# A change to a kernel

A Trainium2 kernel in raw Bass. Each change is traced through the code before it is run; then its result is given, and at the end why.

## The inputs

From the reference program:

~~~python
D_MODEL = 1024
BATCH = 1
SEQ = 256
DEPTH = 1
HEAD_DIM = 64
HEADS_PER_GROUP = 8
ATTN_GROUPS = ((128, 1), (512, 4), (2048, 16))
N_GROUPS = len(ATTN_GROUPS)
N_ATTN_HEADS = N_GROUPS * HEADS_PER_GROUP
ATTN_WIDTH = HEADS_PER_GROUP * HEAD_DIM
QKV_WIDTH = N_GROUPS * 3 * ATTN_WIDTH
BLOCK = 128
POOL_WINDOWS = (2, 4, 8, 16)
POOL_GROUPS = len(POOL_WINDOWS)
POOL_WIDTH = D_MODEL // 2
PGW = POOL_WIDTH // POOL_GROUPS
NUM_BUCKETS = 32
MAX_DISTANCE = 2048
EPS = 1e-6
SPLIT_SIZES = (QKV_WIDTH, ATTN_WIDTH, POOL_WIDTH, POOL_WIDTH, D_MODEL, D_MODEL)
SPLIT_POINTS = (QKV_WIDTH,
                QKV_WIDTH + ATTN_WIDTH,
                QKV_WIDTH + ATTN_WIDTH + POOL_WIDTH,
                QKV_WIDTH + ATTN_WIDTH + 2 * POOL_WIDTH,
                QKV_WIDTH + ATTN_WIDTH + 2 * POOL_WIDTH + D_MODEL)
IN_WIDTH = QKV_WIDTH + ATTN_WIDTH + 2 * POOL_WIDTH + 2 * D_MODEL
DEPTH_2 = 2
GRID_W = 64
CTX_LEN = 256
MIX_HALF = D_MODEL // 2
RET_HEADS = 4
def setup_inputs(seed=0):
    out = dict(first_inputs(seed))
    for name, value in second_inputs(seed + 1).items():
        if name != "x":
            out[name + "_2"] = value
    return out
def setup_inputs(seed=0):
    import zlib
    import numpy as np
    out = dict(_drawn_inputs(seed))
    spreads = {}
    factors = {'norm_g': 3.026,
     'b_ada': 8.0,
     'ev_gla_gk_b_2': 8.0,
     'ev_gla_norm_g_2': 28.425,
     'od_sink_2': 35.451}
    for name, (base, spread) in spreads.items():
        noise = np.random.default_rng([zlib.crc32(name.encode()), seed]).standard_normal(out[name].shape)
        drawn = base * np.exp(spread * noise) if base else spread * noise
        out[name] = __import__('jax').numpy.asarray(drawn.astype(out[name].dtype))
    for name, factor in factors.items():
        out[name] = (out[name] * factor).astype(out[name].dtype)
    return out
~~~

## The kernel

This version passes the check below. Parts that the changes do not touch are left out, as marked.

~~~python
import math
from contextlib import ExitStack
import numpy as np
import concourse.bass as bass
from concourse import mybir
P = 128
D = 1024
KT = D // P
S = 256
NT = S // P
HEADS, HD, GROUPS = 8, 64, 3
DILS = (1, 4, 16)
# ... lines 13 to 15 left out
RH, DK, DV = 4, 64, 128
RANK, TAU = 16, 16.0
CH = 64
QH, KVH, AHD = 16, 4, 64
ALPHA = (2.0 * 2) ** 0.25
EPS_RMS, EPS_LN = 1e-6, 1e-5
NEG = -1e30
UC = 256
W_IN, EV_IN = 8192, 3104
HI, LO, LEAD, GSP, GSA, GSB = 4, 6, 3, 8, 3, 2
# ... lines 26 to 33 left out
def constants():
    p = np.arange(P)
    parts, at, n = [], {}, 0
# ... lines 37 to 42 left out
        at[name] = (n, a.shape[1])
# ... lines 44 to 83 left out
class Count:
# ... lines 85 to 89 left out
    def at(self, back=0):
        return self.n - back
def build(nc, a, out, cst, at, keep, scratch):
# ... lines 93 to 95 left out
    with ctx:
        sems = {}
        def sem(name):
            if name not in sems:
                sems[name] = ctx.enter_context(nc.semaphore(name))
            return sems[name]
# ... lines 102 to 118 left out
        stat = sb("stat", [P, 64])
# ... lines 120 to 123 left out
        bank = [ctx.enter_context(nc.psum_tensor(f"bank{i}", [P, 512], f32)) for i in range(8)]
# ... lines 125 to 127 left out
        ident, anti = const("ident"), const("anti")
        xres = sb("xres", [P, NT, D])
# ... lines 130 to 179 left out
        T = 2 * S
# ... lines 181 to 209 left out
        with ExitStack() as e:
            Y = sb("Y", [P, 4, D], where=e)
            bns = sb("bns", [P, 4, 4, 6], where=e)
            bna = sb("bna", [P, 4, 8], where=e)
            with ExitStack() as e2:
# ... lines 215 to 220 left out
                gtmp = sb("gtmp", [P, T], where=e2)
            grow = {2: grow_ev[:, 0:1, :], 3: grow_ev[:, 1:2, :], 4: Y[:, 2:4, :], 5: Y[:, 0:2, :], 6: Y[:, 2:4, :]}
# ... lines 223 to 232 left out
            o_hi, o_lo = [flat(a_hi)[:, i * 2048:(i + 1) * 2048].rearrange("p (k n) -> p k n", k=KT) for i in range(2)]
# ... lines 234 to 238 left out
        R = [cres[:, i, :] for i in range(2)] + [xres[:, i, :] for i in range(2)]
# ... lines 240 to 246 left out
        def split_pair(u, n=KT * UC):
            return whi[u % HI][:, 0:n], wlo[u % LO][:, 0:n]
# ... lines 249 to 251 left out
        def add(w, c0, cols, banks, kt=KT, k0=0):
# ... lines 253 to 268 left out
        U_EV = len(units)
# ... lines 270 to 282 left out
        U_QKV = len(units)
# ... lines 284 to 288 left out
        U_OD = len(units)
        for c0 in range(0, D, UC):
            add(a["od_w_out_2"][0], c0, UC, 1)
        U_M1 = len(units)
# ... lines 293 to 297 left out
        before = [0]
# ... lines 299 to 333 left out
                   6: (before[U_EV + 12], before[U_EV + 12] + 1)}
        KV_OUT = 10
        U_Q = 88
        LOOP_Q = [[0, 1], [2, 3], [], [4, 5], [6, 7], [], [], []]
        LN_CALL = [0, 2, 4, 5]
        LN_T0 = [24, 32, 40, 48, 56]
# ... lines 340 to 346 stand in the diff
        def at_(v, r, per):
            return v if r is None else v + r * per
        PAIR0, PAIR1 = before[U_EV + 4], before[U_EVO]
        seen, slot = [0] * 4, []
        for t in range(before[-1]):
            i = t % 2 if 24 <= t < 32 else (t - before[U_QKV + 2]) % 2 if before[U_QKV + 2] <= t < before[U_OD] else t % 2 if PAIR0 <= t < PAIR1 and PAIR0 % 2 == 0 else t % 4 if t < PAIR0 else (t - PAIR1) % 4
            slot.append((i, seen[i]))
            seen[i] += 1
        def bk(t):
            return slot[t][0]
        def nth(t):
            return slot[t][1]
        def taken(eng, b):
            eng.wait_ge(free[bk(b)], nth(b) + 1)
        def normalised(eng, call, i):
            eng.wait_ge(ln_odd if i % 2 else ln_even, call + 1)
# ... lines 363 to 365 left out
        load_w, load_k, load_c, load_i, load_v, load_x, load_f = sem("load_w"), sem("load_k"), sem("load_c"), sem("load_i"), sem("load_v"), sem("load_x"), sem("load_f")
        raw_full = [sem(f"raw_full{i}") for i in range(LO)]
        graw_full = [sem(f"graw_full{i}") for i in range(GSA + GSB)]
        pre_full = [sem(f"pre_full{i}") for i in range(GSP)]
        sum_step, pattern = sem("sum_step"), sem("pattern")
        gemv_done, gemv_row, aff_done = sem("gemv_done"), sem("gemv_row"), sem("aff_done")
        hi_done, lo_done, tile_done = sem("hi_done"), sem("lo_done"), sem("tile_done")
        free = [sem(f"bank_free{i}") for i in range(4)]
        vsum, red_done, mod_done = sem("vsum"), sem("red_done"), sem("mod_done")
        filled = sem("filled")
        tr_full, tr_tmp, tr_hi, tr_lo = sem("tr_full"), sem("tr_tmp"), sem("tr_hi"), sem("tr_lo")
        vchain = sem("vector_chain")
        vec_t, vec_c, cvec_done = sem("vec_t"), sem("vec_c"), sem("cvec_done")
        line_mm, line_done, line_out, strip_full = sem("line_mm"), sem("line_done"), sem("line_out"), [sem("strip_full0"), sem("strip_full1")]
        sq_sum, root, x_scaled = sem("sq_sum"), sem("root"), sem("x_scaled")
        mz_part = sem("mz_part")
        pool_mm, pool_ev, mz_tmp = sem("pool_mm"), sem("pool_ev"), sem("mz_tmp")
        at_s, at_mx, at_p, at_t, at_pt, at_pv, at_z = [sem(n) for n in ("at_s", "at_mx", "at_p", "at_t", "at_pt", "at_pv", "at_z")]
        merged, merged_hi, merged_lo = sem("merged"), sem("merged_hi"), sem("merged_lo")
        za_t, at_high, at_low = sem("za_t"), sem("at_high"), sem("at_low")
        rowb, rowb_done = sem("rowb"), sem("rowb_done")
        x_new = sem("x_new")
        load_ctx, load_gk, load_th, load_ln, load_cr = [sem(n) for n in ("load_ctx", "load_gk", "load_th", "load_ln", "load_cr")]
        z_mm, la_done, lg_done = sem("z_mm"), sem("la_done"), sem("lg_done")
        bc_mm, ex_done, qk_done, kt_mm, kir_done, kv_mm, kv_done, s_mm, sc_done, sp_done, o_mm, ss_done, gy_done = \
            [sem(n) for n in ("bc_mm", "ex_done", "qk_done", "kt_mm", "kir_done", "kv_mm", "kv_done", "s_mm",
                              "sc_done", "sp_done", "o_mm", "ss_done", "gy_done")]
        achain, y_scaled = sem("act_chain"), sem("y_scaled")
        q_wide, k_wide, zeroed = sem("q_wide"), sem("k_wide"), sem("zeroed")
        ey_t, ey_hi, ey_lo = sem("ey_t"), sem("ey_hi"), sem("ey_lo")
        ln_var, ln_root, ln_inv, ln_even, ln_odd = [sem(n) for n in ("ln_var", "ln_root", "ln_inv", "ln_even", "ln_odd")]
        sq_done, hid_hi, hid_lo = sem("sq_done"), sem("hid_hi"), sem("hid_lo")
        out_done = sem("out_done")
        load_sk, kq_t, kq_hi, kq_ev, vhi_done = [sem(n) for n in ("load_sk", "kq_t", "kq_hi", "kq_ev", "vhi_done")]
        wa_s, wa_max, wa_exp, wa_rc, wa_n, wa_t, wa_hi, wa_lo, wa_pv, wa_oh, wa_o = [
            sem(n) for n in ("wa_s", "wa_max", "wa_exp", "wa_rc", "wa_n", "wa_t", "wa_hi", "wa_lo", "wa_pv", "wa_oh", "wa_o")]
        wa_sx = sem("wa_sx")
        PAIRS, L_BANK, TQ_BANK = QH // 2 * NT, ((4, 5), (2, 3)), (6, 7, 0, 1)
        def pair(n):
            return n // 4, (n // 2) % 2, 4 * (n // 4) + 2 * (n % 2)
        anti_done = sem("anti_done")
        parts = nc.dram_tensor("distance_parts", [HEADS, 2 * GROUPS * 384], f32r).ap()
# ... lines 408 to 433 left out
        def _(sp_):
# ... lines 435 to 437 left out
            def load(u):
                src, kt, cols, _ = units[u]
# ... lines 440 to 452 left out
            for d in range(2):
                cs = slice(d * RH * DK, (d + 1) * RH * DK)
# ... lines 455 to 557 left out
        def _(pe):
            def col_unit(u, hi, lo, T, b, part=(0, 9)):
                _, kt, cols, banks = units[u]
                wh, wl = [w.rearrange("p (k n) -> p k n", k=kt) for w in split_pair(u, kt * cols)]
                pe.wait_ge(lo_done, u + 1)
                per = 512 // T
# ... lines 564 to 574 left out
            def row_unit(u, hi, lo, tiles, b):
                _, kt, cols, banks = units[u]
                wh, wl = [w.rearrange("p (k n) -> p k n", k=kt) for w in split_pair(u, kt * cols)]
# ... lines 578 to 589 left out
            def col_half(u, c0, hi, lo, b, part=(0, 1), t0=None):
                wh, wl = [w.rearrange("p (k n) -> p k n", k=KT) for w in split_pair(u)]
# ... lines 592 to 603 left out
            def row_half(u, s, hi, lo, part=(0, 1), ready=None):
                b = place[u, s]
                wh, wl = [w.rearrange("p (k n) -> p k n", k=KT) for w in split_pair(u)]
                pe.wait_ge(lo_done, u + 1)
                pe.wait_ge(free[bk(b)], nth(b))
                for n in part:
                    o, ms = bank[bk(b)][:, n * UC:(n + 1) * UC], slice((2 * s + n) * P, (2 * s + n + 1) * P)
# ... lines 611 to 624 left out
            def turn_half(call, tiles):
                for i in tiles:
                    normalised(pe, call, i)
                turn_rows(Y[:, tiles[0]:tiles[0] + 2, :])
# ... lines 629 to 733 left out
            wh, wl = [w.rearrange("p (k n) -> p k n", k=KT) for w in split_pair(0)]
            for k in range(KT):
                pe.wait_ge(tr_lo, k + 1)
                for m in range(NT):
                    ms = slice(m * P, (m + 1) * P)
                    for j, (w, x) in enumerate(((wh, h_hi), (wl, h_hi), (wh, h_lo))):
                        mm = nc.tensor.matmul(bank[0][:, m * UC:(m + 1) * UC], x[:, k, ms], w[:, k, :],
                                              skip_group_check=True, start=(k == 0 and j == 0 and m == 0),
# ... lines 742 to 874 left out
            def low_rank(s):
                b = place[U_EV, s]
                wh, wl = [w.rearrange("p (k n) -> p k n", k=KT) for w in split_pair(U_EV, KT * 2 * RANK)]
# ... lines 878 to 1022 left out
            def evo_tile(j, ks):
                u, b = U_EVO + j, place[U_EVO + j, 0]
                wh, wl = [w.rearrange("p (k n) -> p k n", k=KT) for w in split_pair(u)]
                pe.wait_ge(lo_done, u + 1)
                for n in range(2):
                    for k in ks:
                        for i, (w, x) in enumerate(((wh, a_hi), (wh, a_lo), (wl, a_hi))):
                            mm = nc.tensor.matmul(bank[bk(b)][:, n * UC:(n + 1) * UC], x[:, k, n * P:(n + 1) * P], w[:, k, :],
                                                  start=(n == 0 and k == 4 and i == 0), stop=(k == 3 and i == 2),
                                                  skip_group_check=True)
                if 3 in ks:
                    mm.then_inc(tile_done, 1)
# ... lines 1035 to 1082 left out
            def mlp(u0, hi, lo, Tn, mh, ml, hid0, vecs, js, r, hid=None):
                def at(v, per):
                    return v + r * per
                per, tiles = 8 * Tn // 256, Tn // P
                ht = 4 * Tn // 256
                for j in js:
                    u, b = u0 + j, before[u0 + j]
                    wh, wl = [w.rearrange("p (k n) -> p k n", k=KT) for w in split_pair(u + 8 * r)]
# ... lines 1091 to 1096 stand in the diff
                            pe.wait_ge(free[bk(bt)], at(nth(bt), per // 4))
                        w = 512 // per_bank
                        o = bank[bk(bt)][:, (n % per_bank) * w:(n % per_bank + 1) * w]
                        if u + 8 * r == len(units) - 1 and n == 1:
                            o = bank[6][:, 0:w]
                        for k in range(KT):
                            if j == 4 and n == 0:
                                pe.wait_ge(hid_lo, at(hid0 + (hid[k] if hid else k * ht // KT + 1), ht))
                            if j < 4:
                                trio = [(wh[:, k, n * P:(n + 1) * P], hi[:, k, 0:Tn]), (wl[:, k, n * P:(n + 1) * P], hi[:, k, 0:Tn]),
                                        (wh[:, k, n * P:(n + 1) * P], lo[:, k, 0:Tn])]
                            else:
                                trio = [(mh[:, k, n * P:(n + 1) * P], wh[:, k, :]), (mh[:, k, n * P:(n + 1) * P], wl[:, k, :]),
                                        (ml[:, k, n * P:(n + 1) * P], wh[:, k, :])]
                            for i, (x, y) in enumerate(trio):
                                mm = nc.tensor.matmul(o, x, y, start=(k == 0 and i == 0), stop=(k == KT - 1 and i == 2))
                        if u + 8 * r == len(units) - 1:
                            mm.then_inc(last_half if n else tile_done, 1)
                        elif n % per_bank == per_bank - 1:
                            mm.then_inc(tile_done, 1)
                    if vecs and j in (2, 5):
                        loop_reduce(j, at)
            def loop_reduce(j, at):
                pe.wait_ge(vsum, at(8 * (j // 3 + 1), 16))
                pe.wait_ge(mod_done, at(22 + j // 3, 2))
# ... lines 1122 to 1125 left out
            M0_ARGS = (U_M0, a_hi, a_lo, T, m_hi, m_lo, 0, True)
            col_half(U_M0, 0, a_hi, a_lo, place[U_M0, 0], t0=LN_T0[0])
            col_half(U_M0 + 1, 0, a_hi, a_lo, place[U_M0 + 1, 0], part=(0,))
            turn_half(1, (2, 3))
            col_half(U_M0 + 1, 0, a_hi, a_lo, place[U_M0 + 1, 0], part=(1,))
            col_half(U_M0 + 2, 0, a_hi, a_lo, place[U_M0 + 2, 0])
            col_half(U_M0, S, a_hi, a_lo, place[U_M0, 1], t0=LN_T0[1])
            gate_rows((M0C + 40, M0 + 40), ROW_BANKS[4])
# ... lines 1134 to 1141 stand in the diff
            row_half(U_LAST, 0, m_hi, m_lo, ready=(hid_lo, lambda k: 24 + k + 1))
            row_half(U_LAST + 1, 0, m_hi, m_lo)
            loop_reduce(5, lambda v, per: v + 3 * per)
            row_half(U_LAST + 2, 0, m_hi, m_lo)
            row_half(U_LAST + 3, 0, m_hi, m_lo)
            second_half(U_LAST, 2, m_hi, m_lo, len(vblocks))
            def transpose_q(j):
                taken(pe, before[U_QKV + 2 + j])
# ... lines 1150 to 1155 left out
            def window_logits(n):
# ... lines 1157 to 1165 left out
                for e in range(2):
# ... lines 1167 to 1169 left out
                    nc.tensor.matmul(o[:, cut:cut + P], eye_r[:, :], edge_r[:, qt * P:(qt + 1) * P],
                                     start=False, stop=True, skip_group_check=True).then_inc(wa_s, 1)
# ... lines 1172 to 1218 left out
            for n in range(PAIRS + 4):
                if n < PAIRS:
                    window_logits(n)
                if n == 0:
                    row_unit(U_QKV + 5, a_hi, a_lo, range(NT, TILES), before[U_QKV + 5])
# ... lines 1224 to 1226 left out
                    pe.wait_ge(wa_exp, 2 * PAIRS)
                    gate_rows((M1 + 16,), ROW_BANKS[5])
                if n >= 4:
                    window_values(n - 4)
                if 2 <= n < PAIRS + 2:
# ... lines 1232 to 1241 stand in the diff
            for r in (1, 2, 3):
                mlp(*M1_ARGS, range(8), r)
        @block_.scalar
        def _(act):
            def split_hi(u):
                if u >= len(units):
                    return
                _, kt, cols, _b = units[u]
                act.wait_ge(raw_full[u % LO], 16 * (u // LO + 1))
                if u >= HI:
                    act.wait_ge(tile_done, freed[u - HI])
                nc.scalar.activation(split_pair(u, kt * cols)[0], landing(u, kt * cols), ACT.Copy).then_inc(hi_done, 1)
            def take(b):
                act.wait_ge(tile_done, b + 1)
                return bank[bk(b)]
# ... lines 1257 to 1270 left out
            for m in range(NT):
                nc.scalar.activation(flat(za), xres[:, m, :], ACT.Square, accum_out=stat[:, m:m + 1]).then_inc(sq_sum, 1)
                act.wait_ge(sq_sum, m + 1)
            act.wait_ge(vec_c, 3)
            nc.scalar.activation(stat[:, 2:4], stat[:, 0:2], ACT.Sqrt, bias=stat[:, 40:41], scale=1.0 / D).then_inc(root, 1)
# ... lines 1276 to 1291 left out
            act.wait_ge(tr_full, KT)
            act.wait_ge(aff_done, 1)
            for k in range(KT):
                if k >= 4:
                    act.wait_ge(tr_lo, k - 3)
                nc.scalar.activation(tr4[k % 4], X_BANK[k][:, (k % 2) * S:(k % 2 + 1) * S], ACT.Identity,
                                     bias=mod[:, k:k + 1], scale=aff[:, 0, k:k + 1]).then_inc(tr_tmp, 1)
            split_hi(1)
            split_hi(2)
            for u in range(U_GATES):
# ... lines 1302 to 1307 left out
                src = take(b)[:, :].rearrange("p (m n) -> p m n", m=2)
# ... lines 1309 to 1336 left out
            for n, (h2, qt) in enumerate(steps):
                W = P * (qt + 1)
                for e in range(2):
# ... lines 1340 to 1343 left out
                    last = nc.scalar.activation(prob[e][:, 0:(3 - qt) * W], bank[A_BANK[e][0]][:, 0:(3 - qt) * W], ACT.Exp,
                                                bias=stat[:, c + 2:c + 3], accum_out=stat[:, c + 4:c + 5])
                    if qt:
                        last = nc.scalar.activation(prob[e][:, 2 * W:3 * W], bank[A_BANK[e][1]][:, 0:W], ACT.Exp,
                                                    bias=stat[:, c + 2:c + 3], accum_out=stat[:, c + 5:c + 6])
# ... lines 1349 to 1366 left out
            def affine_rows(t0, c0, scale, shift):
# ... lines 1368 to 1370 left out
                for k in range(KT):
# ... lines 1372 to 1374 left out
                    nc.scalar.activation(trh[k % 4], bank[4 + k // 2][:, (k % 2) * S:(k % 2 + 1) * S], ACT.Identity,
                                         bias=shift(k), scale=scale(k)).then_inc(tr_tmp, 1)
# ... lines 1377 to 1391 left out
            link = Count()
# ... lines 1393 to 1400 left out
            def queries(s):
                b = place[U_EV + 1, s]
                src = take(b)[:, :].rearrange("p (n t) -> p n t", n=2)
# ... lines 1404 to 1501 left out
            def head_roots(g):
                cs = slice(4 - 4 * g, 8 - 4 * g)
# ... lines 1504 to 1589 left out
                                         bank[((4, 5), (6, 4))[s][i]][:, :].rearrange("p (k t) -> p k t", k=2), ACT.Copy).then_inc(ey_hi, 1)
            gemv_take(20)
            gemv_take(21)
            def norm_part(call, y0, r0):
                act.wait_ge(ln_var, call + 1)
                nc.scalar.activation(bna[:, y0:y0 + 2, 2], bna[:, y0:y0 + 2, 1], ACT.Sqrt, bias=stat[:, 41:42]).then_inc(ln_root, 1)
# ... lines 1596 to 1601 stand in the diff
                affine_rows(LN_T0[call], c0, lambda k: aff[:, g, k:k + 1], lambda k: aff[:, g + 1, k:k + 1])
            def second_half(call, nxt):
                norm_part(call, 0, 0)
                split_hi(nxt)
                split_hi(nxt + 1)
                affine_half(call, 0)
                split_hi(nxt + 2)
                split_hi(nxt + 3)
                norm_part(call + 1, 2, 2)
            def hidden(bt, t, dst, src):
                act.wait_ge(tile_done, bt + 1)
                nc.scalar.activation(rel_[:, :], bank[bk(bt)][:, :], ACT.Relu).then_inc(free[bk(bt)], 1)
                act.wait_ge(sq_done, t + 1)
                nc.scalar.activation(dst, src, ACT.Copy).then_inc(hid_hi, 1)
# ... lines 1616 to 1623 left out
            act.wait_ge(res_done, 3)
            take_rows(4)
            for j in range(3):
                if j:
                    split_hi(U_M0 + j + LEAD)
                hidden_half(j, 1, 3 + j)
            split_hi(U_M0 + 3 + LEAD)
            for i in range(2):
                hidden(before[U_M0 + 3] + i, 6 + i, m_hi[:, 6 + i, :], sq_[:, :])
            for j in range(4, 8):
                split_hi(U_M0 + j + LEAD)
            def mlp(u0, Tn, mh, hid0, r, lead=8):
                def at(v, per):
                    return v + r * per
                per = 8 * Tn // 256
# ... lines 1639 to 1645 stand in the diff
                    if j == 0:
                        act.wait_ge(tile_done, at(before[u0], per))
                    for i in range(tn):
                        bt, t = before[u0 + j] + i, tn * j + i
                        act.wait_ge(tile_done, at(bt + 1, per))
# ... lines 1651 to 1656 stand in the diff
            second_half(2, U_QKV)
            def take_transposed(n):
                act.wait_ge(kq_t, n + 1)
                src = bank[4 + n if n < KVH else TQ_BANK[n - KVH]][:, :]
                if n < KVH:
                    nc.scalar.activation(k_hi[:, n, :], src, ACT.Copy).then_inc(kq_hi, 1)
                else:
                    j = n - KVH
                    for half in range(2):
                        hs = slice(64 * half, 64 * half + 64)
                        last = nc.scalar.activation(q_both[hs, 4 * j + half:4 * j + 4:2, :],
                                                    src[hs, :].rearrange("p (a b) -> p a b", a=2), ACT.Copy, scale=AHD ** -0.5)
# ... lines 1669 to 1673 left out
            src = take(b)[:, :].rearrange("p (m h n) -> p m h n", m=2, h=KVH)
# ... lines 1675 to 1677 left out
            last.then_inc(free[bk(b)], 1)
            affine_half(3, S)
            value_rows(0)
            split_hi(U_QKV + 1 + LEAD)
            value_rows(1)
            nc.scalar.activation(eye_r[:, :], ident, ACT.Copy)
            nc.scalar.activation(edge_r[:, :], const("edge"), ACT.Copy)
            for u in range(U_QKV + 2, U_OD):
                split_hi(u + LEAD)
                j = u - U_QKV
                if j == 2:
                    for n in range(KVH):
                        take_transposed(n)
# ... lines 1691 to 1696 stand in the diff
                if n >= 2:
                    act.wait_ge(wa_t, 2 * n - 2)
                for e in range(2):
                    nc.scalar.activation(prob1[2 * (n % 2) + e][:, 0:T], bank[L_BANK[n % 2][e]][:, :], ACT.Exp, bias=w[:, 1, e:e + 1],
                                         accum_out=w[:, 2, e:e + 1]).then_inc(wa_exp, 1)
                nc.scalar.activation(w[:, 4, :], w[:, 3, :], ACT.Exp).then_inc(wa_sx, 1)
# ... lines 1703 to 1723 left out
                    take_transposed(5 + n)
                if n >= 6 and n % 2 == 0:
                    window_out((n - 6) // 2)
                if n == PAIRS + 3:
                    take_rows(5)
# ... lines 1729 to 1742 stand in the diff
            def link(ins):
                ins.then_inc(vchain, 1)
                chain.up()
                dve.wait_ge(vchain, chain.at())
            def split_lo(u):
                if u >= len(units):
                    return
                _, kt, cols, _b = units[u]
                n = kt * cols
                dve.wait_ge(hi_done, u + 1)
                nc.vector.tensor_tensor(split_pair(u, n)[1], landing(u, n), bf(whi[u % HI], n), ALU.subtract).then_inc(lo_done, 1)
            def take(b):
                dve.wait_ge(tile_done, b + 1)
                return bank[bk(b)]
# ... lines 1757 to 1774 left out
            nc.vector.tensor_copy(stat[:, 42:43], stat[:, 40:41]).then_inc(vec_c, 2)
# ... lines 1776 to 1786 left out
            def first_low(k):
                dve.wait_ge(tr_hi, k + 1)
                nc.vector.tensor_tensor(h_lo[:, k, :], tr4[k % 4], h_hi[:, k, :].bitcast(f32), ALU.subtract).then_inc(tr_lo, 1)
# ... lines 1790 to 1797 left out
            for g in range(GROUPS):
                dve.wait_ge(line_mm, g + 1)
                link(nc.vector.tensor_copy(line[:, 0, g, :], LINE_BANK[g][0:HEADS, 0:384]))
                nc.vector.tensor_tensor(line[:, 1, g, :], LINE_BANK[g][0:HEADS, 0:384], line[:, 0, g, :].bitcast(f32),
                                        ALU.subtract).then_inc(line_done, 1)
# ... lines 1803 to 1934 left out
            for u in range(36, 40):
                split_lo(u + LEAD)
                b, j = before[u], u - 36
                cs = slice(j * UC, (j + 1) * UC)
                v = take(b)[:, :].rearrange("p (m n) -> p m n", m=2)
                ins = nc.vector.tensor_tensor(tmpa[:, :, cs], v, spread(grow_a[:, cs], [[0, 2], [1, UC]]), ALU.mult)
# ... lines 1941 to 1951 left out
            def keys(s):
                b = place[U_EV + 2, s]
                src = take(b)[:, :].rearrange("p (n t) -> p n t", n=2)
# ... lines 1955 to 2027 left out
            def unit_scale(g, tiles):
                cs = slice(4 - 4 * g, 8 - 4 * g)
# ... lines 2030 to 2032 left out
            def unit_norm(g):
                cs = slice(4 - 4 * g, 8 - 4 * g)
# ... lines 2035 to 2111 left out
            for s in range(2):
                for i in range(2):
                    dve.wait_ge(ey_hi, 5 + 2 * s + i)
                    cs = slice(s * S, (s + 1) * S)
# ... lines 2116 to 2131 left out
            def gated_stats(b, g, dst, j, y0, alpha=None):
                cs = slice(j * UC, (j + 1) * UC)
                take(b)
                dve.wait_ge(vchain, add_gated(b, nth(b) + 1, g, dst, cs, gtmp, alpha))
                for m in range(2):
                    last = nc.vector.bn_stats(bns[:, y0 + m, j, :], dst[:, m, cs])
                if j == 3:
                    link(last)
            def finish_norm(call, y0, r0):
                for i in range(y0, y0 + 2):
                    last = nc.vector.bn_aggr(bna[:, i, 0:2], bns[:, i, :, :])
                last.then_inc(ln_var, 1)
                dve.wait_ge(ln_root, call + 1)
                link(nc.vector.reciprocal(bna[:, y0:y0 + 2, 3], bna[:, y0:y0 + 2, 2]))
                nc.vector.scalar_tensor_tensor(out=bna[:, y0:y0 + 2, 4], in0=bna[:, y0:y0 + 2, 0], scalar=-1.0,
                                               in1=bna[:, y0:y0 + 2, 3], op0=ALU.mult, op1=ALU.mult).then_inc(ln_inv, 1)
                nc.vector.tensor_scalar(Y[:, y0, :], R[r0], bna[:, y0, 0:1], bna[:, y0, 3:4], ALU.subtract, ALU.mult)\
                    .then_inc(ln_even, 1)
# ... lines 2150 to 2159 left out
            def residual(k, i):
                dve.wait_ge(load_ln, 32 * (k + 1))
                normalised(dve, LN_CALL[k] + (i // 2 if k < 2 else 0), i)
                dst, alpha = R[i if k < 2 else i + 2], (ALPHA, 1.0)[k % 2]
                link(nc.vector.scalar_tensor_tensor(out=dst, in0=Y[:, i, :], scalar=alpha, in1=lrow[:, 0, :],
                                                    op0=ALU.mult, op1=ALU.mult))
                nc.vector.scalar_tensor_tensor(out=dst, in0=lrow[:, 1, :], scalar=alpha, in1=dst,
                                               op0=ALU.mult, op1=ALU.add).then_inc(res_done, 1)
# ... lines 2168 to 2192 left out
            def hidden(bt, t, ml, mh):
                dve.wait_ge(free[bk(bt)], nth(bt) + 1)
                if t:
                    dve.wait_ge(hid_lo, t)
                nc.vector.tensor_tensor(sq_[:, :], rel_[:, :], rel_[:, :], ALU.mult).then_inc(sq_done, 1)
                dve.wait_ge(hid_hi, t + 1)
                src = sq_[:, :] if len(ml.shape) == 2 else sq_[:, :].rearrange("p (m n) -> p m n", m=2)
                nc.vector.tensor_tensor(ml, src, mh.bitcast(f32), ALU.subtract).then_inc(hid_lo, 1)
            def hidden_half(j, s, t):
                hidden(place[U_M0 + j, s], t, *[m[:, 2 * j:2 * j + 2, s * S:(s + 1) * S] for m in (m_lo, m_hi)])
            def loop_quarters(j, at, r):
                for i in LOOP_Q[j]:
                    qq = U_Q + i
                    s_, v_ = gfull(qq)
                    dve.wait_ge(s_, at(v_, 16 * 8 // GSB))
                    for kk in range(2):
                        kt = (i % 4) * 2 + kk
                        if kt == 0:
                            nc.vector.tensor_scalar(acc[:, :], vslot(qq)[:, kk, :], cvec[:, 1, kt:kt + 1],
                                                    None, ALU.mult).then_inc(vsum, 1)
                            continue
                        dve.wait_ge(vsum, at(2 * i + kk, 16))
                        nc.vector.scalar_tensor_tensor(
                            out=acc[:, :], in0=vslot(qq)[:, kk, :], scalar=cvec[:, 1, kt:kt + 1],
                            in1=acc[:, :], op0=ALU.mult, op1=ALU.add).then_inc(vsum, 1)
            def take_loop_mod(n, at, r):
                dve.wait_ge(red_done, at(n + 1, 2))
                o = 4 * (n - 22) if r is None else r * 8 + 4 * (n - 22)
# ... lines 2221 to 2240 stand in the diff
                    nc.vector.scalar_tensor_tensor(out=xres[:, m, hs], in0=xres[:, m, hs], scalar=bna[:, m, 3:4], in1=lrow[:, 1, hs],
                                                   op0=ALU.mult, op1=ALU.add).then_inc(res_done, 1)
            def mlp(u0, Tn, mh, ml, hid0, vecs, r, lead=8, js=range(8), stats=False):
                def at(v, per):
                    return v + r * per
                per = 8 * Tn // 256
# ... lines 2247 to 2253 stand in the diff
                    if vecs:
                        loop_quarters(j, at, r)
                    if vecs and j == 6:
                        take_loop_mod(23, at, r)
                    if j == 4:
                        dve.wait_ge(res_done, RES[1] if tn == 2 else RES[3])
                        dve.wait_ge(rowb_done, 4 if tn == 2 else 6)
                    for i in range(tn):
                        bt, t = before[u0 + j] + i, tn * j + i
                        if j < 4:
                            dve.wait_ge(free[bk(bt)], at(nth(bt) + 1, per // 4))
                            if t or hid0:
                                dve.wait_ge(hid_lo, at(hid0 + t, ht))
                            nc.vector.tensor_tensor(sq_[:, :], rel_[:, :], rel_[:, :], ALU.mult).then_inc(sq_done, 1)
                            dve.wait_ge(hid_hi, at(hid0 + t + 1, ht))
# ... lines 2269 to 2274 stand in the diff
                        elif stats:
                            gated_stats(before[u0] + r * per + per // 2 + j - 4, grow[6][:, 0], xres, j - 4, 0)
                        else:
                            dve.wait_ge(tile_done, at(bt + 1, per))
                            add_gated(bt, at(nth(bt) + 1, per // 4), grow[4 if tn == 2 else 6][:, i],
                                      (cres, xres)[i] if tn == 2 else xres, slice((j - 4) * UC, (j - 3) * UC), trB[bt % 2])
            first = lambda v, per: v
# ... lines 2282 to 2299 left out
            M0_ARGS = (U_M0, T, m_hi, m_lo, 0, True)
# ... lines 2301 to 2315 left out
            def rotate(src, m, dst):
                heads = lambda v: spread(v, [[AHD, 4], [AHD // 2, 2], [1, AHD // 4]])
                q4 = AHD // 4
                cs, sn = [spread(const(n)[:, m * 2 * q4:(m + 1) * 2 * q4], [[0, 4], [q4, 2], [1, q4]]) for n in ("cos", "sin")]
# ... lines 2320 to 2327 left out
            def low_transposed(n):
                dve.wait_ge(kq_hi, n + 1)
                src = bank[4 + n if n < KVH else TQ_BANK[n - KVH]][:, :]
                if n < KVH:
                    nc.vector.tensor_tensor(k_lo[:, n, :], src, k_hi[:, n, :].bitcast(f32), ALU.subtract).then_inc(kq_ev, 1)
# ... lines 2333 to 2341 left out
            def low_values(s):
                dve.wait_ge(vhi_done, s + 1)
                b = place[U_QKV + 1, s]
                nc.vector.tensor_tensor(v_lo[:, 2 * s:2 * s + 2, :], bank[bk(b)][:, :].rearrange("p (m n) -> p m n", m=2),
                                        v_hi[:, 2 * s:2 * s + 2, :].bitcast(f32), ALU.subtract).then_inc(free[bk(b)], 1)
# ... lines 2347 to 2351 left out
            src = take(b)
# ... lines 2353 to 2359 left out
            last.then_inc(free[bk(b)], 1)
            split_lo(U_QKV + 1 + LEAD)
            low_values(1)
            dve.wait_ge(res_done, RES[2])
            def query_rows(j):
                b = before[U_QKV + 2 + j]
                src = take(b)
# ... lines 2367 to 2370 left out
                last.then_inc(free[bk(b)], 1)
# ... lines 2372 to 2383 left out
            def window_sum(n):
# ... lines 2385 to 2387 left out
                nc.vector.reciprocal(w[:, 6, :], w[:, 5, :]).then_inc(wa_rc, 1)
            def window_low(n):
                for e in range(2):
                    dve.wait_ge(wa_hi, 2 * n + e + 1)
                    nc.vector.tensor_tensor(pT_lo[:, :, 2 * (n % 2) + e, :], bank[6 + e][:, :].rearrange("p (b q) -> p b q", b=4),
                                            pT_hi[:, :, 2 * (n % 2) + e, :].bitcast(f32), ALU.subtract).then_inc(wa_lo, 1)
            def window_out(g):
                kv_, qt = g // 2, g % 2
                dve.wait_ge(wa_oh, g + 1)
                for half in range(2):
                    w = (slice(64 * half, 64 * half + 64), slice(2 * kv_, 2 * kv_ + 2), slice(qt * P, (qt + 1) * P))
                    last = nc.vector.tensor_tensor(
                        o_lo[w], bank[g % 2][0:AHD, :].rearrange("p (a b q) -> p a b q", a=2, b=2)[:, :, half, :],
                        o_hi[w].bitcast(f32), ALU.subtract)
                last.then_inc(wa_o, 1)
            dve.wait_ge(load_sk, 16)
            link(nc.vector.tensor_scalar(nsink, sink, -1.0, None, ALU.mult))
            for j in range(3):
                split_lo(U_QKV + 2 + j + LEAD)
                query_rows(j)
                if j == 0:
                    for n in range(KVH):
# ... lines 2410 to 2421 stand in the diff
                    window_sum(n - 1)
                if n in (1, 2):
                    low_transposed(5 + n)
                if n >= 6 and n % 2 == 0:
                    window_out((n - 6) // 2)
            dve.wait_ge(rowb_done, 5)
# ... lines 2428 to 2435 stand in the diff
            M1_ARGS = (U_M1, S, *half_m, 32, False)
            for r in range(3):
                mlp(*M1_ARGS, r)
            mlp(*M1_ARGS, 3, lead=8 - LEAD, stats=True)
INS = ["x", "c", "norm_g", "w_ada", "b_ada", "w_in", "pool_w", "pool_scale", "w_attn_br", "w_pool_br", "w_out",
# ... lines 2441 to 2443 left out
def kernel(**inputs):
# ... lines 2445 to 2452 left out
    table, at, keep = constants()
# ... lines 2454 to 2460 left out
~~~

## The check

Each version is built for the chip and then run in the instruction-level simulator with its race detector on. The run must end, and the outputs must be finite and agree with the reference within bounds. A version can fail by a data race, a semaphore race, a deadlock, NaN or inf, wrong values, a read of memory that it has not written, or a refusal by the build. The simulator fills memory that was never written with NaN and refuses most reads of bytes that still belong to an earlier tile. The race detector takes semaphore waits and drains, with what follows from them, as order. Queue order serves between TensorE's matmuls and transposes, except in the row-tile case below; on another engine it does not order a compute instruction's write after an earlier compute instruction's read, whatever the distance. It also counts as data races, when nothing orders them, two engines on one PSUM bank and 32-partition quadrant, reads included; two matmuls from different row tiles of one tiling mode into one bank and quadrant; and two Pool instructions in which different Q7 cores both read or both write the same 16 partitions, the cores being counted from each operand's start partition. A wait on an engine's compute instruction covers its earlier compute instructions. Most reads of SBUF or PSUM bytes last written under another tensor's name are refused, padding included.

## Change 1, to the kernel above

~~~diff
--- before.py
+++ after.py
@@ -340,7 +340,7 @@
         EV_T0 = (8, 16)
         LN_AFF = [0, 2, 4, 6, 0]
         HID_FIRST = [4, 4, 5, 5, 6, 6, 7, 8]
-        res_done, last_half = sem("res_done"), sem("last_half")
+        res_done, last_half, od_half = sem("res_done"), sem("last_half"), sem("od_half")
         RES = [0, 4, 6, 8, 12]
         ROW_BANKS = {2: (0, 1), 3: (0, 1), 4: (4, 5, 6, 7), 5: (4, 5), 6: (6, 7)}
         TILES = 4
@@ -1091,6 +1091,20 @@
                     pe.wait_ge(lo_done, u + 8 * r + 1)
                     n_out = 2 if j < 4 else tiles
                     per_bank = 512 // Tn if j < 4 else 2
+                    if j == 4 and Tn == S:
+                        pe.wait_ge(free[bk(b)], at(nth(b), per // 4))
+                        for ks in (range(6), range(6, KT)):
+                            for n in range(tiles):
+                                ms = slice(n * P, (n + 1) * P)
+                                for k in ks:
+                                    if n == 0:
+                                        pe.wait_ge(hid_lo, at(hid0 + k * ht // KT + 1, ht))
+                                    for i, (x, y) in enumerate(((mh[:, k, ms], wh[:, k, :]), (mh[:, k, ms], wl[:, k, :]),
+                                                                (ml[:, k, ms], wh[:, k, :]))):
+                                        mm = nc.tensor.matmul(bank[bk(b)][:, n * UC:(n + 1) * UC], x, y, skip_group_check=True,
+                                                              start=(n + k + i == 0), stop=(k == KT - 1 and i == 2))
+                        mm.then_inc(tile_done, 1)
+                        continue
                     for n in range(n_out):
                         bt = b + n // per_bank
                         if n % per_bank == 0:
@@ -1134,8 +1148,9 @@
             col_half(U_M0 + 1, S, a_hi, a_lo, place[U_M0 + 1, 1])
             col_half(U_M0 + 2, S, a_hi, a_lo, place[U_M0 + 2, 1])
             pe.wait_ge(rowb_done, 4)
+            mlp(*M0_ARGS, (3,), 0)
             loop_reduce(2, lambda v, per: v)
-            mlp(*M0_ARGS, range(3, 8), 0, hid=HID_FIRST)
+            mlp(*M0_ARGS, range(4, 8), 0, hid=HID_FIRST)
             for r in (1, 2):
                 mlp(*M0_ARGS, range(8), r)
             mlp(*M0_ARGS, range(4), 3)
@@ -1232,10 +1247,26 @@
                     window_turn(n - 2)
             gate_rows((M1 + 40,), ROW_BANKS[6])
             pe.wait_ge(wa_o, PAIRS // 2)
-            for u in range(U_OD, U_M1):
+            for u in range(U_OD, U_M1 - 1):
                 row_unit(u, o_hi, o_lo, range(NT), before[u])
+            wh, wl = [w.rearrange("p (k n) -> p k n", k=KT) for w in split_pair(U_M1 - 1)]
+            b = before[U_M1 - 1]
+            pe.wait_ge(lo_done, U_M1)
+            pe.wait_ge(free[bk(b)], nth(b))
             pe.wait_ge(rowb_done, 6)
-            turn_half(4, (0, 1))
+            for m, o in enumerate((bank[7], bank[bk(b)])):
+                for k in range(KT):
+                    for j, (w, x) in enumerate(((wh, o_hi), (wh, o_lo), (wl, o_hi))):
+                        mm = nc.tensor.matmul(o[:, 0:UC], x[:, k, m * P:(m + 1) * P], w[:, k, :],
+                                              start=(k == 0 and j == 0), stop=(k == KT - 1 and j == 2))
+                mm.then_inc(tile_done if m else od_half, 1)
+            for m in range(NT):
+                normalised(pe, 4, m)
+                for k in range(KT):
+                    mm = nc.tensor.transpose(bank[4 + k // 2][:, (k % 2) * S + m * P:(k % 2) * S + (m + 1) * P],
+                                             Y[:, m, k * P:(k + 1) * P], ident)
+                    if m:
+                        mm.then_inc(tr_full, 1)
             col_half(U_M1, 0, a_hi, a_lo, before[U_M1], t0=LN_T0[4])
             M1_ARGS = (U_M1, a_hi, a_lo, S, *half_m, 32, False)
             mlp(*M1_ARGS, range(1, 8), 0)
@@ -1596,6 +1627,10 @@
                 act.wait_ge(ln_inv, call + 1)
                 nc.scalar.activation(Y[:, y0 + 1, :], R[r0 + 1], ACT.Identity, bias=bna[:, y0 + 1, 4:5],
                                      scale=bna[:, y0 + 1, 3:4]).then_inc(ln_odd, 1)
+            def tile_roots(after):
+                for m in range(NT):
+                    act.wait_ge(ln_var, after + m + 1)
+                    nc.scalar.activation(bna[:, m:m + 1, 2], bna[:, m:m + 1, 1], ACT.Sqrt, bias=stat[:, 41:42]).then_inc(ln_root, 1)
             def affine_half(call, c0):
                 g = LN_AFF[call]
                 act.wait_ge(aff_done, 3 + LN_CALL.index(call - call % 2))
@@ -1639,7 +1674,7 @@
                 ht = 4 * Tn // 256
                 for j in range(8):
                     tn = Tn // 256
-                    if j < lead:
+                    if j < lead and (j >= 4 or tn == 2):
                         split_hi(u0 + 8 * r + j + LEAD)
                     if j >= 4:
                         continue
@@ -1651,6 +1686,8 @@
                         nc.scalar.activation(rel_[:, :], bank[bk(bt)][:, :], ACT.Relu).then_inc(free[bk(bt)], 1)
                         act.wait_ge(sq_done, at(hid0 + t + 1, ht))
                         nc.scalar.activation(flat(mh)[:, 512 * t:512 * t + 512], sq_[:, :], ACT.Copy).then_inc(hid_hi, 1)
+                    if j < lead and tn == 1:
+                        split_hi(u0 + 8 * r + j + LEAD)
             for r in (1, 2):
                 mlp(U_M0, T, m_hi, 0, r)
             mlp(U_M0, T, m_hi, 0, 3, lead=5)
@@ -1691,6 +1728,7 @@
                 elif j < 5:
                     take_transposed(KVH + j - 3)
             act.wait_ge(load_sk, 16)
+            nc.scalar.activation(stat[:, 61:62], stat[:, 41:42], ACT.Exp)
             def window_exp(n):
                 h0, w = pair(n)[2], wst[:, n % 2, :, :]
                 act.wait_ge(wa_max, n + 1)
@@ -1729,14 +1767,12 @@
             take_rows(6)
             for u in range(U_OD, U_M1):
                 split_hi(u + LEAD)
-            norm_part(4, 0, 2)
+            tile_roots(4)
             affine_half(4, 0)
             for r in range(3):
                 mlp(U_M1, S, half_m[0], 32, r)
             mlp(U_M1, S, half_m[0], 32, 3, lead=8 - LEAD)
-            for m in range(NT):
-                act.wait_ge(ln_var, 6 + m)
-                nc.scalar.activation(bna[:, m:m + 1, 2], bna[:, m:m + 1, 1], ACT.Sqrt, bias=stat[:, 41:42]).then_inc(ln_root, 1)
+            tile_roots(6)
         @block_.vector
         def _(dve):
             chain = Count()
@@ -2221,20 +2257,22 @@
                 c = [M1 + 16, 72 + 16]
                 nc.vector.tensor_tensor(mod[:, bass.ds(o + c[0], 4)], bank[7][:, 0:4], biasT[:, bass.ds(o + c[1], 4)], ALU.add)\
                     .then_inc(mod_done, 1)
+            def tile_stats(src, g, m, alpha):
+                cs, ms = slice(3 * UC, 4 * UC), slice(m * UC, (m + 1) * UC)
+                link(nc.vector.tensor_tensor(gtmp[:, ms], src, g[:, cs], ALU.mult))
+                link(nc.vector.scalar_tensor_tensor(out=xres[:, m, cs], in0=xres[:, m, cs], scalar=alpha, in1=gtmp[:, ms],
+                                                    op0=ALU.mult, op1=ALU.add))
+                link(nc.vector.bn_stats(bns[:, m, 3, :], xres[:, m, cs]))
+                nc.vector.bn_aggr(bna[:, m, 0:2], bns[:, m, :, :]).then_inc(ln_var, 1)
             def last_rows(b, m):
-                cs, ms = slice(3 * UC, 4 * UC), slice(m * UC, (m + 1) * UC)
                 if m:
                     dve.wait_ge(last_half, 1)
-                src = bank[6][:, 0:UC] if m else take(b)[:, 0:UC]
-                link(nc.vector.tensor_tensor(gtmp[:, ms], src, grow[6][:, 0, cs], ALU.mult))
-                link(nc.vector.tensor_tensor(xres[:, m, cs], xres[:, m, cs], gtmp[:, ms], ALU.add))
-                link(nc.vector.bn_stats(bns[:, m, 3, :], xres[:, m, cs]))
-                nc.vector.bn_aggr(bna[:, m, 0:2], bns[:, m, :, :]).then_inc(ln_var, 1)
-                dve.wait_ge(ln_var, 6 + m)
+                tile_stats(bank[6][:, 0:UC] if m else take(b)[:, 0:UC], grow[6][:, 0], m, 1.0)
+                dve.wait_ge(ln_var, 7 + m)
                 dve.wait_ge(load_ln, 32 * 4)
                 link(nc.vector.scalar_tensor_tensor(out=xres[:, m, :], in0=xres[:, m, :], scalar=bna[:, m, 0:1], in1=lrow[:, 0, :],
                                                     op0=ALU.subtract, op1=ALU.mult))
-                dve.wait_ge(ln_root, 6 + m)
+                dve.wait_ge(ln_root, 7 + m)
                 link(nc.vector.reciprocal(bna[:, m:m + 1, 3], bna[:, m:m + 1, 2]))
                 for half in range(2):
                     hs = slice(512 * half, 512 * half + 512)
@@ -2247,7 +2285,7 @@
                 ht = 4 * Tn // 256
                 tn = Tn // 256
                 for j in js:
-                    if j < lead:
+                    if j < lead and (j >= 4 or tn == 2):
                         split_lo(u0 + 8 * r + j + LEAD)
                     if vecs and j == 3:
                         take_loop_mod(22, at, r)
@@ -2269,6 +2307,8 @@
                             fs = slice(512 * t, 512 * t + 512)
                             nc.vector.tensor_tensor(flat(ml)[:, fs], sq_[:, :], flat(mh)[:, fs].bitcast(f32), ALU.subtract)\
                                 .then_inc(hid_lo, 1)
+                            if j < lead and tn == 1:
+                                split_lo(u0 + 8 * r + j + LEAD)
                         elif stats and j == 7:
                             for m in range(NT):
                                 last_rows(bt + r * per, m)
@@ -2410,12 +2450,13 @@
                         low_transposed(n)
                 else:
                     low_transposed(KVH + j - 1)
-            split_lo(U_QKV + 5 + LEAD)
             for n in range(PAIRS + 5):
                 if 3 <= n < PAIRS + 3:
                     window_low(n - 3)
                 if n < PAIRS:
                     window_max(n)
+                if n == 0:
+                    split_lo(U_QKV + 5 + LEAD)
                 if n == 0:
                     query_rows(3)
                 if 1 <= n <= PAIRS:
@@ -2428,8 +2469,17 @@
             affine(4, 2, M1 + 24, M1 + 32).then_inc(aff_done, 1)
             for u in range(U_OD, U_M1):
                 split_lo(u + LEAD)
-                gated_stats(before[u], grow[5][:, 0], xres, u - U_OD, 0, ALPHA)
-            finish_norm(4, 0, 2)
+                if u < U_M1 - 1:
+                    gated_stats(before[u], grow[5][:, 0], xres, u - U_OD, 0, ALPHA)
+            for m in range(NT):
+                if m == 0:
+                    dve.wait_ge(od_half, 1)
+                tile_stats((take(before[U_M1 - 1]) if m else bank[7])[:, 0:UC], grow[5][:, 0], m, ALPHA)
+            for m, finished in enumerate((ln_even, ln_odd)):
+                dve.wait_ge(ln_root, 5 + m)
+                link(nc.vector.reciprocal(bna[:, m:m + 1, 3], bna[:, m:m + 1, 2]))
+                nc.vector.tensor_scalar(Y[:, m, :], xres[:, m, :], bna[:, m, 0:1], bna[:, m, 3:4], ALU.subtract, ALU.mult)\
+                    .then_inc(finished, 1)
             low_half(4, 0)
             residual(2, 0)
             residual(2, 1)
~~~

### Trace

1. Inventory, in diff order.
- New semaphore `od_half`.
- PE `mlp`, `j == 4 and Tn == S`: k split into 0–5 and 6–7, both n halves in one bank.
- PE: M0 unit 3 goes before `loop_reduce(2, ...)`.
- PE: the last output unit `U_M1 - 1` is split by tile into `bank[7]` (signals `od_half`) and `bank[bk(b)]` (signals `tile_done`). Its transposes go m-outer into banks 4–7, with `tr_full` on m=1.
- ACT: `tile_roots`; `split_hi` moves behind the hidden work for tn==1; an Exp is written to `stat[:, 61:62]`; `norm_part(4,0,2)` goes.
- DVE: `tile_stats` is shared by `last_rows` (counts shifted from 6 to 7) and the output unit; `split_lo` moves for tn==1; `split_lo(U_QKV+5+LEAD)` sits after `window_max(0)`; `gated_stats` is skipped for `U_M1 - 1`; two reciprocals and two normalisations go on DVE, signalling `ln_even` and `ln_odd`.

2. The j==4 block. Does splitting k break the accumulation? `start=(n + k + i == 0)` is true once, at n=0, k=0, i=0. It clears the whole bank's bits over the written quadrants. The n=1 columns then find clear bits and overwrite at k=0; after that both halves add through k=7. The Trainium skill's PSUM page allows exactly this: first_mm only on the first matmul, disjoint columns. The `hid_lo` wait with ht=4 is hid0 + k//2 + 1 (k*4//8), from 33 at k=0 to 36 at k=7, taken at n=0 before n=1 uses the same k. One `tile_done` follows. Sound.

3. M0 unit 3 ahead of `loop_reduce`. Does DVE wait on something the new order delays? In this pass (r=0) DVE does `take_loop_mod(22)`, which needs `red_done`, after the hidden work of unit 3. PE's unit 3 needs `lo_done` (split earlier, in `second_half`) and the banks' `free` counts from earlier tiles. It needs none of its own hidden results, so PE reaches the reduction. No cycle.

4. Split order for tn==1. At j, `split_hi(u0+8r+j+3)` runs after hidden j. Of the splits, PE at j needs only `lo_done` of unit j, whose split came at j-3. The freed unit for j+3 is j+3-6=j-3, already consumed. DVE places `split_lo` in the j<4 branch, while j>=4 still splits at the top: each unit is split once. Moving `split_lo(U_QKV+5+LEAD)` behind `window_max(0)` is also safe: PE issues `window_logits(0)` before `row_unit(U_QKV + 5...)`.

5. Norm counts. Calls 0–3 leave `ln_var` at 4. The two `tile_stats` raise it to 5 and 6; `tile_roots(4)` waits for 5 and 6, and DVE waits `ln_root` 5+m. The final pair gives 7 and 8, with `tile_roots(6)` waiting for 7 and 8 and `last_rows` for 7+m. `ln_even` and `ln_odd` each rise to 5, as `normalised(..., 4, m)` needs. All agree.

6. `bank[7]`. Is it clear when the m=0 half is written? `rowb_done, 6` is waited first, covering the gate rows in ROW_BANKS[6]=(6,7), and `wa_o, PAIRS // 2` came earlier for the window work. DVE reads bank 7 after `od_half`. The transposes with k=6,7 write bank 7 only after `normalised(pe, 4, 0)`, an increment that DVE makes after both reads. Closed by that wait.

7. Y aliases. `grow[5]` is `Y[:, 0:2, :]`. `tile_stats` reads Y[:,0,768:1024] for both tiles, each read linked through `vchain`, before `Y[:, m, :]` is written. `bn_aggr` follows a linked `bn_stats`, and that wait covers the earlier unlinked slices of `bns`. Column 61 lies inside `stat` [P,64]; its other users, if any, are in left-out lines. ACT's per-chunk wait in `affine_rows` is also left out, so a PE/ACT meeting in one of banks 4–7 cannot be decided.

8. The bank accounting of unit `U_M1 - 1`. PE takes its tile b by `pe.wait_ge(free[bk(b)], nth(b))` and signals `tile_done`. Who gives the bank back? Before, DVE did `gated_stats(before[u], ...)`, which calls `add_gated(b, nth(b) + 1, ...)`. That body is left out, but its second argument is the tile's post-release count, in `mlp` also `at(nth(bt) + 1, per // 4)`. ACT executes `continue` for j >= 4 and has only splits in the output-unit loop, so release of a gated tile belongs to this DVE call; without it even the old waits on `nth` could not be met.

9. The new code skips that call: `if u < U_M1 - 1: gated_stats(...)`. In its place `tile_stats` reads `take(before[U_M1 - 1])`. `take` only waits `tile_done`. The reading instruction is `link(nc.vector.tensor_tensor(gtmp[:, ms], src, ...))`, and `link` increments `vchain`. The next three instructions increment `vchain`, `vchain` and `ln_var`. The two normalisations increment `vchain`, `ln_even` and `ln_odd`. Nothing touches `free[bk(b)]`.

10. Does anything need that increment? For t >= PAIR1 outside the attention range, slots are (t - PAIR1) % 4. Let b be in bank i with nth(b)=n. Units of U_M1 take one tile each, so U_M1 is b+1, U_M1+1 is b+2, U_M1+2 is b+3 and U_M1+3 is b+4, again bank i with nth=n+1. Units j=0,1,2 use the other three banks, released by the first three output units, and pass. At j=3, r=0, n=0, PE executes `pe.wait_ge(free[bk(bt)], at(nth(bt), per // 4))`, a wait for n+1. Earlier tiles of bank i supply n, and the tile that should supply the last one never does.

11. Could another engine supply it? The next ACT increment of `free[i]` is the Relu for tile b+4, which waits for `tile_done` of that tile, which PE produces after its wait. DVE then waits for `free` or `hid_lo` behind that Relu. The circle is closed on every schedule. `last_rows` had the same omission harmlessly, since no tile follows it; sharing its body moved the omission to a place with successors.

12. Weighing: the missing release is certain given that `add_gated` is the releaser, and stops PE in the first pass of the last MLP at its fourth unit. The possible bank 4–7 meeting rests on unseen lines and is only possible. The forecast is a hang, with PE, ACT and DVE waiting on one another over `free[bk(before[U_M1 + 3])]`.

Verdict before the run: it deadlocks (chance of passing: 7 in 100).

### Result

The version deadlocked.

~~~text
DeadlockException: Deadlock detected!
simulate(): machine quiescent with 42 timeline(s) still parked — deadlock:
  core 0 I-12782: parked on SemWait { wait: SyncWait { sync_type: semaphore, id: 136, ant_name: Some("tile_done"), wait_mode: sem_ge_imm, wait_value: Some(158), wait_reg: None }, receive_overhead_ns: 8 }
  core 0 I-15302: parked on SemWait { wait: SyncWait { sync_type: semaphore, id: 140, ant_name: Some("bank_free3"), wait_mode: sem_ge_imm, wait_value: Some(32), wait_reg: None }, receive_overhead_ns: 11 }
  core 0 I-15543: parked on SemWait { wait: SyncWait { sync_type: semaphore, id: 96, ant_name: Some("barrier_Pool_Activation_PE_DVE_SP_gather"), wait_mode: sem_ge_imm, wait_value: Some(4), wait_reg: None }, receive_overhead_ns: 8 }
  core 0 I-300: parked on SemWait { wait: SyncWait { sync_type: semaphore, id: 136, ant_name: Some("tile_done"), wait_mode: sem_ge_imm, wait_value: Some(158), wait_reg: None }, receive_overhead_ns: 0 }
  core 0 I-9792: parked on SemWait { wait: SyncWait { sync_type: semaphore, id: 140, ant_name: Some("bank_free3"), wait_mode: sem_ge_imm, wait_value: Some(31), wait_reg: None }, receive_overhead_ns: 29 }
[cut]
~~~

## Trying a fix

Steps 8 to 11 found it. The waits fit `bank_free3` at 30: PE's `nth(bt)` needs 31, DVE's `nth(bt) + 1` needs 32, and ACT's `tile_done` 158 awaits that tile. The tile-1 bank read in `tile_stats` must supply the release; `last_rows` has no successor.

~~~diff
--- before.py
+++ after.py
@@ -2258,7 +2258,12 @@
                 nc.vector.tensor_tensor(mod[:, bass.ds(o + c[0], 4)], bank[7][:, 0:4], biasT[:, bass.ds(o + c[1], 4)], ALU.add)\
                     .then_inc(mod_done, 1)
-            def tile_stats(src, g, m, alpha):
+            def tile_stats(src, g, m, alpha, b=None):
                 cs, ms = slice(3 * UC, 4 * UC), slice(m * UC, (m + 1) * UC)
-                link(nc.vector.tensor_tensor(gtmp[:, ms], src, g[:, cs], ALU.mult))
+                ins = nc.vector.tensor_tensor(gtmp[:, ms], src, g[:, cs], ALU.mult)
+                if b is None:
+                    link(ins)
+                else:
+                    ins.then_inc(free[bk(b)], 1)
+                    dve.wait_ge(free[bk(b)], nth(b) + 1)
                 link(nc.vector.scalar_tensor_tensor(out=xres[:, m, cs], in0=xres[:, m, cs], scalar=alpha, in1=gtmp[:, ms],
                                                     op0=ALU.mult, op1=ALU.add))
@@ -2475,5 +2480,6 @@
                 if m == 0:
                     dve.wait_ge(od_half, 1)
-                tile_stats((take(before[U_M1 - 1]) if m else bank[7])[:, 0:UC], grow[5][:, 0], m, ALPHA)
+                tile_stats((take(before[U_M1 - 1]) if m else bank[7])[:, 0:UC], grow[5][:, 0], m, ALPHA,
+                           before[U_M1 - 1] if m else None)
             for m, finished in enumerate((ln_even, ln_odd)):
                 dve.wait_ge(ln_root, 5 + m)
~~~

The last read of the tile's bank now raises its `free` count once, so PE gets 31 and the later Relu 32. DVE waits on that same increment before it reads `gtmp`, which replaces the `vchain` link, and no instruction carries two increments. The next increment follows PE's wait, so it cannot race. What remains open is an ACT read meeting PE's transposes in banks 4 to 7, or a use of `stat` column 61, both resting on left-out lines. Chance of passing: 86 in 100.

The patched version passed the check.

The run confirms that one restored increment on the tile's last bank read ends the hang. It does not show behaviour on a chip, where the patched version was not run. The patch cures the fault: the wait on `free` takes the place of the `vchain` wait, so no part of the change is given up. The two remaining risks in the forecast rested on left-out lines, and the check raised neither.

## Why change 1 failed

The deciding rule comes from the code's own counting: every tile that has a successor in its bank must add one to `free` of that bank after its last read. Before the change the `gated_stats` call protected this tile, likely through the left-out body of `add_gated`. A chip would hang too, since the Trainium skill's page on debugging hangs lists unsatisfiable semaphore waits as a cause (not run).

The trace in hindsight. The forecast of a hang was right, and for the right cause; steps 8 to 11 decided it. Step 8 rested on the left-out body of `add_gated`; the pass with an explicit `free` increment bears its reading out.

Step 4 slips on a number. With `HI, LO, LEAD, GSP, GSA, GSB = 4, 6, 3, 8, 3, 2`, the wait `freed[u - HI]` in `split_hi` concerns unit j+3-4 = j-1, not j-3. Its conclusion holds: unit j-1 is consumed before ACT finishes the hidden work of unit j.

Step 7 left open a PE/ACT meeting in banks 4–7 and other users of `stat` column 61. The patched version alters neither and passed, so the check raised neither.

To carry over. When a change replaces the helper that consumes a PSUM tile, list every semaphore the helper incremented and find the waits that need each of those increments, such as the wait before the next tile in the same bank. An omission harmless for the kernel's last tile hangs one that has successors.
